# A change to a kernel

A Trainium2 kernel in raw Bass for eight cores. Each change is traced through the code before it is run; then its result is given, and at the end why.

## The inputs

From the reference program:

~~~python
D_MODEL = 2048
BATCH = 1
SEQ = 512
DEPTH = 1
N_HEADS_A = 8
HEAD_DIM_A = 128
D_A = N_HEADS_A * HEAD_DIM_A
MOBA_BLOCK = 256
MOBA_TOPK = 3
Q_CHUNK = 32
N_BUCKETS = 32
MAX_DISTANCE = 128
N_HEADS_B = 8
QK_DIM_B = 128
V_DIM_B = 128
D_B_QK = N_HEADS_B * QK_DIM_B
D_B = N_HEADS_B * V_DIM_B
RET_CHUNK = 128
ROT_BASE = 10000.0
D_PLE = 256
EPS = 1e-6
SPLIT_SIZES = (D_A, D_A, D_A, D_A, D_B_QK, D_B_QK, D_B, D_B, D_MODEL, D_MODEL)
D_IN = sum(SPLIT_SIZES)
kernel_name = 'hybrid_moba_retention_gated_block'
_drawn_inputs = setup_inputs
def setup_inputs(seed: int = 0) -> dict:
    key = jax.random.key(seed)
    ks = jax.random.split(key, 13)
    f32 = jnp.float32
    nrm = lambda k, shape, s: jax.random.normal(k, shape, f32) * s
    return {
        'x': nrm(ks[0], (BATCH, SEQ, D_MODEL), 1.0),
        'p': nrm(ks[1], (DEPTH, BATCH, SEQ, D_PLE), 1.0),
        'g_mix': 1.0 + nrm(ks[2], (DEPTH, D_MODEL), 0.02),
        'w_in': nrm(ks[3], (DEPTH, D_MODEL, D_IN), D_MODEL ** -0.5),
        'w_a': nrm(ks[4], (DEPTH, D_A, D_MODEL), D_A ** -0.5),
        'w_b': nrm(ks[5], (DEPTH, D_B, D_MODEL), D_B ** -0.5),
        'w_out': nrm(ks[6], (DEPTH, D_MODEL, D_MODEL), D_MODEL ** -0.5),
        'g_ple': 1.0 + nrm(ks[7], (DEPTH, D_MODEL), 0.02),
        'w_ple_gate': nrm(ks[8], (DEPTH, D_MODEL, D_MODEL), D_MODEL ** -0.5),
        'w_ple_proj': nrm(ks[9], (DEPTH, D_PLE, D_MODEL), D_PLE ** -0.5),
        'rel_bias': nrm(ks[10], (N_BUCKETS, N_HEADS_A), 0.5),
        'g_final': 1.0 + nrm(ks[11], (D_MODEL,), 0.02),
    }
def setup_inputs(seed=0):
    import zlib
    import numpy as np
    out = dict(_drawn_inputs(seed))
    spreads = {}
    factors = {'g_mix': 4.705, 'g_ple': 8.0, 'rel_bias': 3.112, 'g_final': 2.905}
    for name, (base, spread) in spreads.items():
        noise = np.random.default_rng([zlib.crc32(name.encode()), seed]).standard_normal(out[name].shape)
        drawn = base * np.exp(spread * noise) if base else spread * noise
        out[name] = __import__('jax').numpy.asarray(drawn.astype(out[name].dtype))
    for name, factor in factors.items():
        out[name] = (out[name] * factor).astype(out[name].dtype)
    return out
~~~

## The kernel

This version passes the check below. Parts that the changes do not touch are left out, as marked.

~~~python
from contextlib import ExitStack
import numpy as np
import concourse.bass as bass
from concourse import mybir
CORES = 8
P = 128
S, D = 512, 2048
NH, DH = 8, 128
D_A = NH * DH
D_PLE = 256
EPS = 1e-6
BUCKETS, MAX_DISTANCE = 32, 128
BLOCK = 256
ROT_BASE = 10000.0
MASK = -1.0e30
BIG = 1.0e38
KT = D // P
TT = S // P
OWN = S // CORES
PER = OWN // TT
CH = 512
STEP = 2 * CH
PAIRS = NH // 2
CHUNKS = KT // 2
REV = S + PER
WIDTH = [(TT - kt) * P for kt in range(TT)]
SEEN = [sum(WIDTH[:kt]) for kt in range(TT + 1)]
F32, F32R = mybir.dt.float32, mybir.dt.float32r
ACT = mybir.ActivationFunctionType
ALU = mybir.AluOpType
AX = mybir.AxisListType
COPY = ACT.Copy
SCALE = float(DH) ** -0.5
UNITS = [("q_b", "h", KT), ("q_a", "h", KT), ("z_b", "h", KT), ("z_a", "h", KT), ("g_b0", "h", KT), ("g_b1", "h", KT),
         ("g_a0", "h", KT), ("g_a1", "h", KT), ("ple0", "p", 2), ("ple1", "p", 2), ("b0", "y_b", NH), ("b1", "y_b", NH),
         ("a0", "y_a", NH), ("a1", "y_a", NH), ("out0", "m", KT), ("out1", "m", KT), ("gate0", "x1", KT),
         ("gate1", "x1", KT)]
UNIT = {name: i for i, (name, *_) in enumerate(UNITS)}
ACC = {"q_b": 4, "q_a": 5, "z_b": 4, "z_a": 5, "g_b0": 4, "g_b1": 4, "g_a0": 4, "g_a1": 4, "ple0": 4, "ple1": 4, "b0": 4,
       "b1": 5, "a0": 0, "a1": 2, "out0": 4, "out1": 5, "gate0": 0, "gate1": 3}
TURN_BANK, SCORE_BANK, FOLD_BANK, MEAN_BANK = 6, 7, 5, 2
Y_BANK = 7, 1
RING = 9
HIS = 3
CTX_RING = 3
X_SLOTS, EXTRA_SLOTS = 16, 4
LONG = {"own": 0.87, "keys": 5.45, "fold": 0.87, "fold_turn": 0.45, "scores_a": 3.5, "ctx": 1.75, "val": 0.87,
        "unit_turn": 0.45, "scores_b": 0.87, "turn_p": 0.45, "turn_a": 0.4, "x_rms": 1.7, "y_turn": 0.45}
BLOCK_LONG = 1.52
BLOCKS = "own", "keys", "fold", "val", "xT", "xn"
LEAD = 4.0
SPLIT_AHEAD = 4
class Plan:
    def __init__(self):
        self.entries, self.due = [], []
        self.pe, self.dma, self.s = 9.0, 3.0, 0
        self.own = []
        self.hold = False
    def emit(self, kind, *rest):
        if kind in BLOCKS:
            self.entries.append((kind, self.s) + rest)
            self.s += 1
            self.dma += BLOCK_LONG
        else:
            self.entries.append((kind,) + rest)
        self.pe += LONG.get(kind, 0.0)
    def flush(self, everything=False):
        while self.due and (everything or self.due[0][0] <= self.pe):
            self.emit(*self.due.pop(0)[1])
    def job(self, delay, *entry):
        self.due.append((self.pe + delay, entry))
        self.due.sort(key=lambda d: d[0])
    def step(self, kind, *rest):
        self.emit(kind, *rest)
        self.hold = False
        self.flush()
    def split(self, *block):
        at, passed = len(self.entries), 0
        while at and self.entries[at - 1][0] not in ("keys", "x_square", "split") and passed < SPLIT_AHEAD:
            at -= 1
            passed += self.entries[at][0] in BLOCKS
        self.entries.insert(at, ("split",) + block)
    def want(self, *names):
        for name in names:
            self.own += [(UNIT[name], k) for k in range(UNITS[UNIT[name]][2])]
    def own_step(self):
        u, k = self.own.pop(0)
        self.emit("own", u, k)
        self.flush()
        name, _, steps = UNITS[u]
        if k == steps - 1:
            self.hold = True
            self.job(0.1, "unit_out", u)
            if name[:2] == "q_" or name[0] == "a" or name[:3] == "out":
                self.job(1.4, "unit_turn", u)
                self.job(2.0, "unit_in", u)
            if name[:4] == "gate":
                self.job(1.0, "unit_in", u)
    def fill(self, most=99, least=0):
        n = 0
        while self.own and n < most and (n < least or (not self.hold and self.dma + BLOCK_LONG <= self.pe - LEAD)):
            self.own_step()
            n += 1
def make_plan():
    plan = Plan()
    step, job, fill = plan.step, plan.job, plan.fill
    plan.emit("load", "gains")
    plan.want("q_b", "q_a", "z_b", "z_a", "g_b0", "g_b1", "g_a0", "g_a1", "ple0", "ple1")
    for k in range(CHUNKS):
        plan.split("xT", k)
        plan.split("keys", 0, k)
        plan.emit("xT", k)
        step("keys", 0, k)
        plan.emit("x_square", k)
        if k == 0:
            for name in ("x_f", "eyes", "x_tok"):
                plan.emit("load", name)
            plan.dma += 3.0
            job(0.0, "own_scale")
            job(3.0, "own_rms")
        if k == 3:
            plan.emit("load", "bias")
            plan.emit("load", "turn")
            plan.dma += 2.0
            job(0.0, "bias_row")
        if k == 5:
            plan.emit("load", "decay")
            plan.dma += 3.0
        if k:
            fill()
    job(3.0, "x_rms")
    for j in range(4):
        job(0.0, "k_turn", 0, j)
        job(2.0 + 0.1 * j, "k_sum", 0, j)
    fill(least=6)
    plan.flush()
    for k in range(CHUNKS):
        plan.split("keys", 1, k)
        step("keys", 1, k)
        if k == 1:
            for i in range(2):
                at = 7.0 * i + 4.0
                for delay, name in ((0.0, "scores_b"), (1.2, "decay"), (2.4, "turn_b"), (3.4, "p_b")):
                    job(at + delay, name, i)
        if k == 5:
            plan.emit("load", "bias_table")
        fill()
    for j in range(4):
        job(0.0, "k_turn", 1, j)
        job(2.0 + 0.1 * j, "k_sum", 1, j)
    for i in range(2):
        at = 7.0 * i + 10.0
        for delay, name in ((0.0, "scores_b"), (1.2, "decay"), (2.4, "turn_b"), (3.4, "p_b")):
            job(at + delay, name, 2 + i)
    def context(n):
        step("ctx", n)
        plan.emit("ctx_out", n)
    def turn(c, g):
        plan.emit("fold_turn", c, g)
        plan.emit("fold_in", c, g)
    def fold(c, g):
        step("fold", c, g)
        plan.emit("fold_out", c, g)
    values = []
    def value():
        if values:
            step("val", values.pop(0))
    def scores(c):
        plan.emit("xn", c)
        step("scores_a", c)
        plan.emit("split", "xn", c)
    d = 0
    for c in range(CHUNKS):
        fold(c, 0)
        fill(most=1, least=1)
        value()
        fill(least=1)
        fold(c, 1)
        fill(most=2)
        value()
        fill(least=0 if c else 1)
        turn(c, 0)
        if c >= 4:
            context(d)
            values.append(d)
        if c:
            scores(c - 1)
        else:
            fill(least=1)
        turn(c, 1)
        if c >= 4:
            context(d + 1)
            values.append(d + 1)
            d += 2
    fill(most=1, least=1)
    value()
    fill(least=1)
    value()
    context(d)
    values.append(d)
    scores(CHUNKS - 1)
    for b in range(TT):
        at = 3.2 * b
        for delay, name in ((0.0, "soft"), (2.6, "exp"), (3.4, "norm"), (5.4, "turn_a"), (6.2, "p_a")):
            job(at + delay, name, b)
    context(d + 1)
    values.append(d + 1)
    d += 2
    for d in range(d, 2 * KT, 2):
        fill(most=1, least=1)
        value()
        fill(least=1)
        value()
        if d == KT:
            job(0.3, "y_out", 0)
            job(3.0, "y_turn", 0)
            job(3.6, "y_in", 0)
            plan.flush(everything=True)
        if d == KT + 4:
            plan.want("b0", "b1")
            plan.emit("load", "g_rows")
        fill()
        context(d)
        context(d + 1)
        values += [d, d + 1]
    fill(most=1, least=1)
    value()
    fill(most=1, least=1)
    value()
    job(0.3, "y_out", 1)
    job(1.4, "y_turn", 1)
    job(2.0, "y_in", 1)
    while plan.own:
        plan.own_step()
    plan.flush(everything=True)
    plan.want("a0", "a1")
    while plan.own:
        plan.own_step()
    for name in ("out", "gate"):
        pair = UNIT[name + "0"], UNIT[name + "1"]
        plan.own = [(u, k) for half in range(2) for u in pair for k in range(half * KT // 2, (half + 1) * KT // 2)]
        if name == "gate":
            job(2.5, "x1_rms")
        while plan.own:
            plan.own_step()
    plan.flush(everything=True)
    plan.emit("finish")
    return plan.entries
PLAN = make_plan()
STREAM = [e for e in PLAN if e[0] in BLOCKS]
WEIGHTS = [e for e in STREAM if e[0] not in ("xT", "xn")]
W_OF = {(e[0],) + e[2:]: w for w, e in enumerate(WEIGHTS)}
S_OF = {(e[0],) + e[2:]: e[1] for e in STREAM}
SPLIT_OF = {e[1:]: n for n, e in enumerate(e for e in PLAN if e[0] == "split")}
RING_SLOT = X_SLOTS
HI_SLOT = RING_SLOT + RING
EXTRA_SLOT = HI_SLOT + HIS
SLOTS = EXTRA_SLOT + EXTRA_SLOTS
def share_slots():
    lands, highs = {}, {}
    free = [(RING_SLOT + i, None) for i in range(RING)]
    high = [(HI_SLOT + i, None) for i in range(HIS)]
    queue = list(range(len(STREAM)))
    def give():
        while free and queue:
            lands[queue.pop(0)] = free.pop(0)
    splits_left = 2 * CHUNKS
    for e in PLAN:
        give()
        if e[0] == "split" and S_OF[e[1:]] not in lands:
            raise ValueError(f"{e} comes before a slot for its block")
        if e[0] == "split" and e[1] == "keys":
            highs[S_OF[e[1:]]] = high.pop(0)
            splits_left -= 1
        if e[0] in ("own", "fold", "val", "keys"):
            former = "step", W_OF[(e[0],) + e[2:]]
            free.append((lands[e[1]][0], former))
            if e[0] == "keys":
                (high if len(high) < splits_left else free).append((highs[e[1]][0], former))
        elif e[0] == "split" and e[1] in ("xT", "xn"):
            free.append((lands[S_OF[e[1:]]][0], (e[1], e[2])))
        elif e[0] == "scores_a" and e[1] == CHUNKS - 1:
            free += [(EXTRA_SLOT + i, ("scores_a", e[1])) for i in range(EXTRA_SLOTS)]
        elif e[0] == "ctx" and e[1] >= KT and e[1] % 2:
            i = (e[1] - KT) // 2
            free += [(i, ("ctx", e[1])), (CHUNKS + i, ("ctx", e[1]))]
    give()
    return lands, highs
LANDS, HIGHS = share_slots()
def own_positions(core):
    i, tile = np.arange(OWN) // TT, np.arange(OWN) % TT
    return P * (TT - 1 - tile) + PER * core + PER - 1 - i
def shape_constants(core):
    f = np.float32
    pos = own_positions(core)
    dist = int(pos[0]) - np.arange(REV)
    n = np.maximum(dist, 0)
    exact = BUCKETS // 2
    large = exact + (np.log(np.maximum(n, 1).astype(f) / f(exact)) / f(np.log(MAX_DISTANCE / exact))
                     * f(BUCKETS - exact)).astype(np.int32)
    bucket = np.where(n < exact, n, np.minimum(large, BUCKETS - 1))
    onehot = ((np.arange(BUCKETS)[:, None] == bucket[None]) & (dist >= 0)[None]).astype(f)
    mask = np.broadcast_to(np.where(dist >= 0, f(0), f(MASK)), (NH, REV)).astype(f)
    theta = (f(1) / (f(ROT_BASE) ** np.linspace(0, 1, DH // 2, dtype=f))).astype(f)
    ang = (np.arange(S, dtype=f)[:, None] * theta[None]).astype(f).T
    cos, sin = np.cos(ang).astype(f), np.sin(ang).astype(f)
    cos, sin = np.concatenate([cos, cos]), np.concatenate([-sin, sin])
    gamma = 1.0 - 2.0 ** (-5.0 - np.arange(NH))
    diff = pos[:, None] - np.arange(S)[None, :]
    decay = np.where(diff >= 0, gamma[:, None, None] ** np.maximum(diff, 0), 0.0).astype(f)
    decay = decay.reshape(PAIRS, P, S).transpose(1, 0, 2)
    eye, own = np.eye(P, dtype=f), np.eye(OWN, dtype=f)
    turn = np.stack([cos, sin], axis=1)
    eyes = np.concatenate([eye, np.tile(own, (2, 2))], axis=1)
    return {"c_onehot": onehot, "c_mask": mask, "c_turn": turn, "c_turn_own": np.ascontiguousarray(turn[:, :, pos]),
            "c_decay": np.ascontiguousarray(decay), "c_eyes": eyes}
def hybrid_block(nc, w_stream, x_t, x_n, x_f, x_tok, p_own, gains, g_final, rel_bias, c_onehot, c_mask, c_turn, c_turn_own,
                 c_decay, c_eyes, out):
    bias_row = nc.dram_tensor("bias_row", [NH, REV], F32)
    top = [(nc.sbuf_base + 31) // 32 * 32]
    def place(name, shape, dt=F32):
        offset = top[0]
        top[0] += (4 * int(np.prod(shape[1:])) + 31) // 32 * 32
        assert top[0] <= nc.sbuf_usable_end, (name, top[0], nc.sbuf_usable_end)
        return nc.alloc_sbuf_tensor_at(name, shape, dt, offset=offset), offset
    def overlay(base, size):
        used = [0]
        def put(name, shape, dt=F32):
            offset = base + used[0]
            used[0] += 4 * int(np.prod(shape[1:]))
            assert used[0] <= size, (name, used[0], size)
            return nc.alloc_sbuf_tensor_at(name, shape, dt, offset=offset)
        return put
    KIB = 1024
# ... lines 335 to 342 left out
    over_slots, over_raw = overlay(x_at, 4 * STEP * SLOTS), overlay(x_at, 4 * STEP * SLOTS)
    slots = [over_slots(f"slot{i}", [P, STEP], F32R) for i in range(SLOTS)]
    raw = [over_raw(f"raw{i}", [P, STEP]) for i in range(SLOTS)]
    k_rot, k_at = place("k_rot", [P, 4, S])
# ... lines 347 to 413 left out
    with ExitStack() as ctx:
        bank = [ctx.enter_context(nc.psum_tensor(f"bank{i}", [P, CH], F32)) for i in range(8)]
        key_banks, turn_bank, score_bank, fold_bank = bank[0:4], bank[TURN_BANK], bank[SCORE_BANK], bank[FOLD_BANK]
        moba = bank[0][:, :], bank[1][:, 0:WIDTH[1]], bank[2][:, 0:WIDTH[2]], bank[1][:, WIDTH[1]:CH]
        def sem(name):
            return ctx.enter_context(nc.semaphore(name))
        raw_landed = {slot: sem(f"raw_landed{slot}") for slot in sorted({slot for slot, _ in LANDS.values()})}
        gains_landed, own_landed, row_landed = sem("gains_landed"), sem("own_landed"), sem("row_landed")
        eyes_landed, bias_in_landed, turn_landed = sem("eyes_landed"), sem("bias_in_landed"), sem("turn_landed")
# ... lines 423 to 439 left out
        fold_out_done, fold_turned, qk_hi_ready, qk_lo_ready = (sem("fold_out_done"), sem("fold_turned"), sem("qk_hi_ready"),
                                                                sem("qk_lo_ready"))
        scores_a_done, scaled, gate_summed = sem("scores_a_done"), sem("scaled"), sem("gate_summed")
        gate_finite, cap_ready, biased, max_ready = sem("gate_finite"), sem("cap_ready"), sem("biased"), sem("max_ready")
        exp_done, row_inv_ready, probs_a_ready, p_a_turned = (sem("exp_done"), sem("row_inv_ready"), sem("probs_a_ready"),
                                                              sem("p_a_turned"))
        pA_hi_ready, pA_lo_ready = sem("pA_hi_ready"), sem("pA_lo_ready")
        ctx_done, ctx_ready = sem("ctx_done"), sem("ctx_ready")
        y_squared, y_root, y_inv_ready = sem("y_squared"), sem("y_root"), sem("y_inv_ready")
        y_gated, y_normed, y_turned, y_ready = sem("y_gated"), sem("y_normed"), sem("y_turned"), sem("y_ready")
        b_gated, a_gated, merged_ready, m_ready = sem("b_gated"), sem("a_gated"), sem("merged_ready"), sem("m_ready")
        x1_ready, x1_squared, x1_f_ready = sem("x1_ready"), sem("x1_squared"), sem("x1_f_ready")
        x1_summed, x1_root, inv1_ready, inv1_half_ready = (sem("x1_summed"), sem("x1_root"), sem("inv1_ready"),
                                                           sem("inv1_half_ready"))
        gate_tanh, gate_added, x2_ready, x2_squared, x2_scaled = (sem("gate_tanh"), sem("gate_added"), sem("x2_ready"),
                                                                  sem("x2_squared"), sem("x2_scaled"))
        x2_summed, x2_root, inv2_ready, result_ready = sem("x2_summed"), sem("x2_root"), sem("inv2_ready"), sem("result_ready")
        out_stored = sem("out_stored")
        block = ctx.enter_context(nc.Block())
        def blocks(tile):
            return tile.rearrange("p (b t) -> p b t", t=OWN)
        def tiles(row):
            return row.rearrange("p (j c) -> p j c", c=P)
        def per_token(row):
            return row.unsqueeze(1).broadcast_to([P, NH, OWN])
        def raw_of(s):
            return raw[LANDS[s][0]][:, :]
        def landing(s):
            slot = LANDS[s][0]
            return raw_landed[slot], 16 * sum(LANDS[t][0] == slot for t in range(s + 1))
        def raw_wait(eng, s):
            semaphore, value = landing(s)
            eng.wait_ge(semaphore, value)
        def acc_of(unit):
            return bank[ACC[UNITS[unit][0]]]
        emptied = {"q_b": (nat_ready, 1), "q_a": (nat_ready, 2), "z_b": (z_ready, 1), "z_a": (z_ready, 2),
                   "g_b0": (g_ready, 1), "g_b1": (g_ready, 2), "g_a0": (g_ready, 3), "g_a1": (g_ready, 4),
                   "ple0": (ple_ready, 1), "ple1": (ple_ready, 2), "b0": (b_gated, 1), "b1": (b_gated, 2),
                   "a0": (a_gated, 1), "a1": (a_gated, 2), "out0": (x1_ready, 1), "out1": (x1_ready, 2)}
        def unit_done(eng, unit):
            eng.wait_ge(step_done, W_OF["own", unit, UNITS[unit][2] - 1] + 1)
        def context_bank(n):
            return bank[3 if n % 2 == 0 or n < KT // 2 else FOLD_BANK if n < KT else 0]
        turn_units = [e[1] for e in PLAN if e[0] == "unit_turn"]
        def parts_of(kind, *rest):
            if kind == "xT":
                k = rest[0]
                return [t[:, 2 * k:2 * k + 2, :].rearrange("p k n -> p (k n)") for t in (xT_hi, xT_lo)]
            if kind == "xn":
                k = rest[0]
                return [t[:, 2 * k:2 * k + 2, :, :].rearrange("p k t n -> p (k t n)") for t in (xn_hi, xn_lo)]
            s = S_OF[(kind,) + rest]
            return slots[HIGHS[s][0]][:, :], slots[LANDS[s][0]][:, :]
        def pB_part(weights, kt, pair):
            n = TT - kt
            part = weights[:, SEEN[kt]:SEEN[kt] + n * P].rearrange("p (b h t) -> p h b t", b=n, h=NH)
            return part[:, 2 * pair:2 * pair + 2, :, :]
        def turned_pair(kt):
            n = TT - kt
            part = score_bank[:, kt * P:(kt + 1) * P].rearrange("p (h t b) -> p h b t", h=2, b=TT)
            return part[:, :, 0:n, :]
        turned_fold = turn_bank[:, :].rearrange("p (f n b) -> p f b n", f=2, b=TT)
        def by_block(folded, c, g):
            half = CH // TT // 2
            return folded[:, c % 2, :, :].rearrange("p f (b n) -> p f b n", b=TT)[:, :, :, g * half:(g + 1) * half]
        def pA_part(weights, kt, b):
            return weights[:, SEEN[kt] + b * P:SEEN[kt] + (b + 1) * P]
        @block.sync
        def _(sp):
            def slot_empty(former):
                if former is None:
                    return
                kind, i = former
                if kind == "step":
                    sp.wait_ge(step_done, i + 1)
                elif kind == "scores_a":
                    sp.wait_ge(scores_a_done, i + 1)
                elif kind == "ctx":
                    sp.wait_ge(ctx_done, i + 1)
                else:
                    sp.wait_ge(lo_ready, SPLIT_OF[kind, i] + 1)
                    if kind == "xT":
                        sp.wait_ge(x_squared, i + 1)
            w = 0
            for e in PLAN:
                kind = e[0]
                if kind in BLOCKS:
                    s = e[1]
                    slot_empty(LANDS[s][1])
                    if kind == "xT":
                        src = x_t[e[2]]
                    elif kind == "xn":
                        src = x_n[e[2]]
                    else:
                        src = w_stream[w]
                        w += 1
                    semaphore, _ = landing(s)
                    sp.dma_start(raw_of(s), src).then_inc(semaphore, 16)
                elif kind == "load":
                    what = e[1]
                    if what == "gains":
                        sp.dma_start(g_cols[:, :, :], gains).then_inc(gains_landed, 16)
                    elif what == "x_f":
                        sp.dma_start(h[:, :, :], x_f).then_inc(own_landed, 16)
                    elif what == "eyes":
                        sp.dma_start(eyes[:, :], c_eyes).then_inc(eyes_landed, 16)
                    elif what == "x_tok":
                        sp.dma_start(x_row[:, :, :], x_tok).then_inc(row_landed, 16)
                    elif what == "bias":
                        sp.dma_start(rel_sb[:, :], rel_bias).then_inc(bias_in_landed, 16)
                        sp.dma_start(onehot[:, :], c_onehot).then_inc(bias_in_landed, 16)
                        sp.dma_start(mask_row[:, :], c_mask).then_inc(bias_in_landed, 16)
                        sp.dma_start(p_sb[:, :, :], p_own).then_inc(p_landed, 16)
                    elif what == "turn":
# ... lines 554 to 573 left out
        def _(pool):
            pool.wait_ge(inv_x_ready, 1)
            pool.wait_ge(decay_landed, 16)
            for pair in range(PAIRS):
                for i in range(2):
                    if i:
                        pool.wait_ge(decay_scaled, 2 * pair + 1)
                    pool.tensor_tensor(decay[:, pair, :], decay[:, pair, :], inv_x[:, :], ALU.mult
                                       ).then_inc(decay_scaled, 1)
        @block.tensor
        def _(pe):
            def passes(acc, st_hi, st_lo, mv_hi, mv_lo, first, last):
                pe.matmul(acc, st_hi, mv_hi, start=first, stop=False)
                pe.matmul(acc, st_hi, mv_lo, start=False, stop=False)
                return pe.matmul(acc, st_lo, mv_hi, start=False, stop=last)
            def split_ready(*what):
                pe.wait_ge(hi_ready, SPLIT_OF[what] + 1)
                pe.wait_ge(lo_ready, SPLIT_OF[what] + 1)
            def halves(acc, st, left, right, first, last):
                pe.matmul(acc[0:OWN, :], st, left, start=first, stop=last)
                return pe.matmul(acc[OWN:P, :], st, right, start=first, stop=last)
            def key_bank_empty(n):
                pe.wait_ge(k_cos, n + 1)
                pe.wait_ge(k_swapped, 2 * (n + 1))
            def own_step(s, u, k):
                name, operand, steps = UNITS[u]
                if k == 0:
                    former = [other for other, *_ in UNITS[:u] if ACC[other] == ACC[name]]
                    if former:
                        pe.wait_ge(*emptied[former[-1]])
                    elif name == "q_a":
                        pe.wait_ge(bias_added, 2)
                    if name == "b1":
                        pe.wait_ge(ctx_ready, KT)
                    if name in ("a0", "gate1"):
                        pe.wait_ge(ctx_ready, 2 * KT)
                    if name == "a1":
                        pe.wait_ge(pA_lo_ready, TT)
                    if operand == "h":
                        pe.wait_ge(h_ready, 1)
                    elif operand == "p":
                        pe.wait_ge(p_landed, 16)
                    elif operand in ("y_a", "y_b"):
                        pe.wait_ge(y_ready, 1 if operand == "y_b" else 2)
                if operand == "m" and k in (0, KT // 2):
                    pe.wait_ge(m_ready, 1 if k == 0 else 2)
                if operand == "x1" and k in (0, KT // 2):
                    pe.wait_ge(x1_f_ready, 1 if k == 0 else 2)
                raw_wait(pe, s)
                st = {"h": h, "p": p_sb, "y_a": y_a, "y_b": y_b, "m": m_f, "x1": x1_f}[operand]
                halves(acc_of(u), st[:, k, :], raw_of(s)[:, 0:CH], raw_of(s)[:, CH:], k == 0, k == steps - 1
                       ).then_inc(step_done, 1)
            def keys_step(half, k):
                split_ready("xT", k)
                split_ready("keys", half, k)
                hi, lo = parts_of("keys", half, k)
                for kk in range(2):
                    for j in range(4):
                        if k == 0 and kk == 0 and half:
                            key_bank_empty(j)
                        cols = slice(kk * CH + j * DH, kk * CH + (j + 1) * DH)
                        mm = passes(key_banks[j][:, :], hi[:, cols], lo[:, cols],
                                    xT_hi[:, 2 * k + kk, :], xT_lo[:, 2 * k + kk, :],
                                    k == 0 and kk == 0, k == CHUNKS - 1 and kk == 1)
                mm.then_inc(step_done, 1)
            def fold_step(s, c, g):
# ... lines 640 to 653 left out
            def scores_a_step(c):
                pe.wait_ge(qk_lo_ready, 2 * (c + 1))
                if c == 0:
                    key_bank_empty(7)
                for f in range(2):
                    ft = 2 * c + f
                    hi, lo = tiles(qk_hi[:, c % 2, f, :]), tiles(qk_lo[:, c % 2, f, :])
                    for b in range(TT):
                        w = WIDTH[b]
                        mm = passes(moba[b], hi[:, b, :], lo[:, b, :], xT_hi[:, ft, 0:w], xT_lo[:, ft, 0:w],
                                    ft == 0 and b < 3, ft == KT - 1 and b != 1)
                mm.then_inc(scores_a_done, 1)
            def ctx_bank(n):
                return context_bank(n)
            def ctx_step(n):
                br, d = divmod(n, KT)
                if d == 0:
                    if br == 0:
                        pe.wait_ge(pB_lo_ready, PAIRS)
                    else:
                        pe.wait_ge(pA_lo_ready, TT)
                if br == 0 and d % 2 == 0:
                    split_ready("xn", d // 2)
                if ctx_bank(n) is fold_bank:
                    pe.wait_ge(fold_out_done, 2 * CHUNKS)
# ... lines 679 to 687 left out
            def val_step(s, n):
                br, d = divmod(n, KT)
                pe.wait_ge(ctx_ready, n + 1)
                if d == 0:
                    if br == 0:
                        pe.wait_ge(pB_lo_ready, PAIRS)
                    else:
                        pe.wait_ge(pA_lo_ready, TT)
                raw_wait(pe, s)
                acc = bank[Y_BANK[br]]
                for i in range(PAIRS):
                    for w in range(2):
                        head = 2 * i + w
                        mm = pe.matmul(acc[w * OWN:(w + 1) * OWN, i * P:(i + 1) * P], ctx_sb[:, n % CTX_RING, head * OWN:(head + 1) * OWN],
                                       raw_of(s)[:, head * DH:(head + 1) * DH], start=d == 0 and i == 0,
                                       stop=d == KT - 1 and i == PAIRS - 1)
                mm.then_inc(step_done, 1)
            def turn_row(row):
                for j in range(4):
                    mm = pe.transpose(turn_bank[:, j * P:(j + 1) * P], row[:, j * P:(j + 1) * P], ident)
                return mm
            pe.wait_ge(consts_set, 2)
            for e in PLAN:
                kind = e[0]
                if kind == "own":
                    own_step(*e[1:])
                elif kind == "keys":
                    keys_step(*e[2:])
                elif kind == "fold":
                    fold_step(*e[1:])
                elif kind == "val":
                    val_step(*e[1:])
                elif kind == "scores_a":
                    scores_a_step(e[1])
                elif kind == "ctx":
                    ctx_step(e[1])
                elif kind == "own_rms":
                    pe.wait_ge(own_squared, 1)
                    pe.wait_ge(eyes_landed, 16)
                    pe.matmul(turn_bank[:, 0:1], join, own_ss[:, :], start=True, stop=True).then_inc(own_summed, 1)
                elif kind == "bias_row":
                    pe.wait_ge(bias_in_landed, 48)
                    for i in range(2):
                        part = slice(i * REV // 2, (i + 1) * REV // 2)
                        acc = (score_bank, bank[ACC["q_a"]])[i]
                        pe.matmul(acc[0:NH, 0:REV // 2], rel_sb[:, :], onehot[:, part], start=True, stop=True
                                  ).then_inc(bias_mm, 1)
                elif kind == "x_rms":
                    pe.wait_ge(x_summed, CHUNKS - 1)
                    pe.wait_ge(bias_added, 1)
# ... lines 738 to 740 left out
                    mm.then_inc(x_mean_done, 1)
                elif kind == "scores_b":
                    pair = e[1]
                    pe.wait_ge(q_rotated, 1)
# ... lines 745 to 749 left out
                    for w in range(2):
                        mm = pe.matmul(score_bank[w * OWN:(w + 1) * OWN, :], q_b[:, 2 * pair + w, :],
                                       k_rot[:, (2 * pair + w) % 4, :], start=True, stop=True)
                    mm.then_inc(scores_b_done, 1)
                elif kind == "turn_b":
                    pe.wait_ge(probs_b_ready, e[1] + 1)
                    for kt in range(TT):
                        mm = pe.transpose(score_bank[:, kt * P:(kt + 1) * P], probs[:, kt * P:(kt + 1) * P], ident)
                    mm.then_inc(p_b_turned, 1)
                elif kind == "fold_turn":
                    n = 2 * e[1] + e[2]
                    pe.wait_ge(fold_out_done, n + 1)
                    if n:
                        pe.wait_ge(qk_lo_ready, n)
                    else:
                        pe.wait_ge(q_a_ready, 1)
                        pe.wait_ge(q_rotated, 1)
                    for f in range(2):
                        for i in range(2):
                            to, of = (2 * f + i) * P, (2 * i + f) * P
                            mm = pe.transpose(turn_bank[:, to:to + P], nat[:, n % 2, of:of + P], ident)
                    mm.then_inc(fold_turned, 1)
                elif kind == "turn_a":
                    b = e[1]
                    pe.wait_ge(probs_a_ready, b + 1)
                    for kt in range(TT - b):
                        mm = pe.transpose(moba[b][:, kt * P:(kt + 1) * P], probs_a[:, SEEN[b] + kt * P:SEEN[b] + (kt + 1) * P],
                                          ident)
                    mm.then_inc(p_a_turned, 1)
                elif kind == "y_turn":
                    br = e[1]
                    if br == 0:
                        pe.wait_ge(qk_lo_ready, 2 * CHUNKS)
                        pe.wait_ge(y_normed, 1)
                    else:
                        pe.wait_ge(y_ready, 1)
                        pe.wait_ge(y_gated, 2)
                    turn_row(y_row).then_inc(y_turned, 1)
                elif kind == "unit_turn":
                    u = e[1]
                    name = UNITS[u][0]
                    n = turn_units.index(u)
                    if name in ("q_b", "q_a"):
                        pe.wait_ge(nat_ready, n + 1)
# ... lines 794 to 830 left out
        def _(act):
            act.wait_ge(consts_set, 2)
            act.activation(root_warm[:, :], eps_col[:, :], ACT.Square)
            for e in PLAN:
                kind = e[0]
                if kind == "split":
# ... lines 837 to 839 left out
                    raw_wait(act, s)
                    if what[0] == "xT":
                        i = what[1]
                        act.wait_ge(gains_landed, 16)
# ... lines 844 to 847 left out
                    else:
                        if what[0] == "xn":
                            act.wait_ge(scores_a_done, what[1] + 1)
                        elif HIGHS[s][1] is not None:
                            act.wait_ge(step_done, HIGHS[s][1][1] + 1)
                        act.activation(hi, raw_of(s), COPY).then_inc(hi_ready, 1)
                elif kind == "x_square":
                    i = e[1]
                    if i >= 3:
                        act.wait_ge(x_summed, i - 2)
                    raw_wait(act, S_OF["xT", i])
                    act.activation(x_sq[:, 1 + i % 2 if i else 0, :], raw_of(S_OF["xT", i]), ACT.Square).then_inc(x_squared, 1)
                elif kind == "own_scale":
                    act.wait_ge(row_landed, 16)
# ... lines 862 to 866 left out
                elif kind == "bias_row":
                    act.wait_ge(bias_added, 2)
                    act.dma_start(bias_row[:, :], bias_vec[:, :]).then_inc(bias_stored, 16)
                elif kind == "x_rms":
                    act.wait_ge(x_mean_done, 1)
                    act.activation(inv_x[:, :], score_bank[:, :], ACT.Sqrt, bias=eps_col[:, :], scale=1.0 / D
                                   ).then_inc(x_root, 1)
                elif kind == "unit_out":
# ... lines 875 to 898 left out
                    elif name[:4] == "gate":
# ... lines 900 to 903 left out
                        if i:
                            act.activation(root_warm[:, :], eps_col[:, :], ACT.Sqrt)
                elif kind == "unit_in":
                    u = e[1]
                    name = UNITS[u][0]
                    if name in ("q_b", "q_a"):
# ... lines 910 to 912 left out
                        else:
                            act.wait_ge(q_cos, 1)
                            for to, at in ((0, 64), (64, 0)):
                                act.activation(q_swap[to:to + 64, :, :], blocks(turn_bank[at:at + 64, :]), COPY
                                               ).then_inc(q_swapped, 1)
                    elif name in ("a0", "a1"):
# ... lines 919 to 926 left out
                elif kind == "k_turn":
# ... lines 928 to 931 left out
                    act.wait_ge(k_cos, n + 1)
                    for to, at in ((0, 64), (64, 0)):
                        act.activation(k_swap[to:to + 64, j, :], key_banks[j][at:at + 64, :], COPY).then_inc(k_swapped, 1)
                elif kind == "p_b":
                    pair = e[1]
# ... lines 937 to 942 left out
                elif kind == "fold_out":
                    n = 2 * e[1] + e[2]
                    act.wait_ge(step_done, W_OF[("fold",) + e[1:]] + 1)
                    if n >= 2:
                        act.wait_ge(fold_turned, n - 1)
                    act.activation(nat[:, n % 2, :], fold_bank[:, :], COPY).then_inc(fold_out_done, 1)
                elif kind == "fold_in":
# ... lines 950 to 954 left out
                    act.activation(by_block(qk_hi, c, g), turned_fold, COPY).then_inc(qk_hi_ready, 1)
                elif kind == "exp":
                    b = e[1]
                    act.wait_ge(max_ready, b + 1)
                    part = probs_a[:, SEEN[b]:SEEN[b + 1]]
                    act.activation(part, part, ACT.Exp, bias=neg_max[:, b:b + 1], accum_out=row_sum[:, b:b + 1]
                                   ).then_inc(exp_done, 1)
                elif kind == "p_a":
                    b = e[1]
                    act.wait_ge(p_a_turned, b + 1)
# ... lines 965 to 967 left out
                elif kind == "ctx_out":
                    n = e[1]
                    act.wait_ge(ctx_done, n + 1)
                    if n >= CTX_RING:
                        act.wait_ge(step_done, W_OF["val", n - CTX_RING] + 1)
                    acc = context_bank(n)
                    act.activation(ctx_sb[:, n % CTX_RING, :].rearrange("p (n b) -> p n b", b=TT),
                                   acc[:, :].rearrange("p (b n) -> p n b", b=TT), COPY, scale=gmix_col[:, n % KT:n % KT + 1]
                                   ).then_inc(ctx_ready, 1)
                elif kind == "y_out":
                    if e[1] == 0:
                        act.wait_ge(step_done, W_OF["val", KT - 1] + 1)
                        act.wait_ge(probs_a_ready, TT)
                        act.wait_ge(p_a_turned, TT)
# ... lines 982 to 1001 left out
        def _(dve):
            dve.memset(eps_col[:, :], EPS).then_inc(consts_set, 1)
            dve.memset(ones[:, :], 1.0).then_inc(consts_set, 1)
            for e in PLAN:
# ... lines 1006 to 1115 left out
                elif kind == "k_turn":
                    half, j = e[1:]
                    dve.wait_ge(step_done, W_OF["keys", half, CHUNKS - 1] + 1)
                    dve.wait_ge(turn_landed, 32)
                    if half:
# ... lines 1121 to 1150 left out
                elif kind == "soft":
# ... lines 1152 to 1154 left out
                    if b == 0:
                        dve.wait_ge(scores_a_done, CHUNKS)
                        dve.wait_ge(table_landed, 16 * NH)
                        dve.wait_ge(probs_b_ready, PAIRS)
                    dve.tensor_tensor(part, moba[b], inv_x[:, 0:w], ALU.mult).then_inc(scaled, 1)
                    dve.wait_ge(scaled, b + 1)
                    if b < 2:
                        dve.tensor_reduce(gate_sum[:, :], part[:, 0:BLOCK], AX.X, ALU.add).then_inc(gate_summed, 1)
# ... lines 1163 to 1172 left out
                    else:
                        dve.tensor_tensor(part, part, rel, ALU.add).then_inc(biased, 1)
                        dve.wait_ge(biased, b + 3)
                    dve.tensor_reduce(neg_max[:, b:b + 1], part, AX.X, ALU.max, negate=True).then_inc(max_ready, 1)
                elif kind == "norm":
                    b = e[1]
# ... lines 1179 to 1184 left out
                elif kind == "p_a":
                    b = e[1]
                    dve.wait_ge(pA_hi_ready, b + 1)
                    for kt in range(TT - b):
                        done = dve.tensor_tensor(pA_part(pA_lo, kt, b), moba[b][:, kt * P:(kt + 1) * P],
                                                 pA_part(pA_hi, kt, b).bitcast(F32), ALU.subtract)
                    done.then_inc(pA_lo_ready, 1)
                elif kind == "y_out":
                    br = e[1]
                    dve.wait_ge(step_done, W_OF["val", br * KT + KT - 1] + 1)
                    dve.wait_ge(z_ready, 2)
                    dve.wait_ge(y_turned if br else y_squared, 1)
# ... lines 1197 to 1218 left out
def own_columns(w):
    return w.reshape(P, 4, 2, P).transpose(0, 2, 1, 3).reshape(P, STEP)
def stream_blocks(w_in, w_a, w_b, w_out, w_pg, w_pp):
    at = {name: i * D_A for i, name in enumerate(["q_a", "k_a", "v_a", "z_a", "q_b", "k_b", "v_b", "z_b"])}
# ... lines 1223 to 1252 left out
def to_rows(x):
    return np.ascontiguousarray(x.reshape(OWN, 2, 4, 2, P).transpose(3, 0, 1, 2, 4).reshape(P, 2, CH))
def unpack(rows):
    return rows.reshape(2, OWN, 2, 4, P).transpose(1, 2, 3, 0, 4).reshape(OWN, D)
def kernel(**inputs):
# ... lines 1258 to 1272 left out
    for core in range(CORES):
# ... lines 1274 to 1282 left out
    args = {name: nc.dram_tensor(f"in_{name}", a.shape, F32, kind="ExternalInput").ap() for name, a in maps[0].items()}
    out = nc.dram_tensor("out", [P, 2, CH], F32, kind="ExternalOutput").ap()
# ... lines 1285 to 1288 left out
    for core in range(CORES):
# ... lines 1290 to 1292 left out
~~~

## The check

Each version is built for the chip and then run in the instruction-level simulator with its race detector on. The run must end, and the outputs must be finite and agree with the reference within bounds. A version can fail by a data race, a semaphore race, a deadlock, NaN or inf, wrong values, a read of memory that it has not written, or a refusal by the build. The simulator fills memory that was never written with NaN and refuses most reads of bytes that still belong to an earlier tile.

## Change 1, to the kernel above

~~~diff
--- before.py
+++ after.py
@@ -44,18 +44,22 @@
 HIS = 3
 CTX_RING = 3
 X_SLOTS, EXTRA_SLOTS = 16, 4
-LONG = {"own": 0.87, "keys": 5.45, "fold": 0.87, "fold_turn": 0.45, "scores_a": 3.5, "ctx": 1.75, "val": 0.87,
-        "unit_turn": 0.45, "scores_b": 0.87, "turn_p": 0.45, "turn_a": 0.4, "x_rms": 1.7, "y_turn": 0.45}
-BLOCK_LONG = 1.52
+LONG = {"own": 0.87, "keys": 5.6, "fold": 0.9, "fold_turn": 0.6, "scores_a": 3.85, "ctx": 2.0, "val": 0.9,
+        "unit_turn": 0.65, "scores_b": 1.0, "turn_b": 0.6, "turn_a": 0.55, "x_rms": 2.0, "y_turn": 0.6}
+DRAWN_OUT, DRAWN_OUT_END = 1.06, 180.0
+BLOCK_LONG = 1.53
 BLOCKS = "own", "keys", "fold", "val", "xT", "xn"
 LEAD = 4.0
 SPLIT_AHEAD = 4
+BLOCK_AHEAD = 3
+SOFT = (0.0, 3.4, 4.2, 8.0, 8.7), (3.0, 6.2, 7.0, 10.6, 11.2), (5.6, 8.6, 9.4, 12.6, 13.1), (7.6, 10.4, 11.2, 14.4, 14.9)
+KEPT = 6
 class Plan:
     def __init__(self):
         self.entries, self.due = [], []
         self.pe, self.dma, self.s = 9.0, 3.0, 0
         self.own = []
-        self.hold = False
+        self.hold, self.keep = False, 0
     def emit(self, kind, *rest):
         if kind in BLOCKS:
             self.entries.append((kind, self.s) + rest)
@@ -63,7 +67,7 @@
             self.dma += BLOCK_LONG
         else:
             self.entries.append((kind,) + rest)
-        self.pe += LONG.get(kind, 0.0)
+        self.pe += LONG.get(kind, 0.0) * (DRAWN_OUT if self.pe < DRAWN_OUT_END else 1.0)
     def flush(self, everything=False):
         while self.due and (everything or self.due[0][0] <= self.pe):
             self.emit(*self.due.pop(0)[1])
@@ -92,13 +96,14 @@
             self.hold = True
             self.job(0.1, "unit_out", u)
             if name[:2] == "q_" or name[0] == "a" or name[:3] == "out":
-                self.job(1.4, "unit_turn", u)
-                self.job(2.0, "unit_in", u)
+                late = 1.6 if name[:2] == "q_" else 0.0
+                self.job(1.4 + late, "unit_turn", u)
+                self.job(2.0 + late, "unit_in", u)
             if name[:4] == "gate":
                 self.job(1.0, "unit_in", u)
     def fill(self, most=99, least=0):
         n = 0
-        while self.own and n < most and (n < least or (not self.hold and self.dma + BLOCK_LONG <= self.pe - LEAD)):
+        while len(self.own) > self.keep and n < most and (n < least or (not self.hold and self.dma + BLOCK_LONG <= self.pe - LEAD)):
             self.own_step()
             n += 1
 def make_plan():
@@ -128,7 +133,7 @@
             plan.dma += 3.0
         if k:
             fill()
-    job(3.0, "x_rms")
+    job(5.0, "x_rms")
     for j in range(4):
         job(0.0, "k_turn", 0, j)
         job(2.0 + 0.1 * j, "k_sum", 0, j)
@@ -200,9 +205,8 @@
     values.append(d)
     scores(CHUNKS - 1)
     for b in range(TT):
-        at = 3.2 * b
-        for delay, name in ((0.0, "soft"), (2.6, "exp"), (3.4, "norm"), (5.4, "turn_a"), (6.2, "p_a")):
-            job(at + delay, name, b)
+        for at, name in zip(SOFT[b], ("soft", "exp", "norm", "turn_a", "p_a")):
+            job(at, name, b)
     context(d + 1)
     values.append(d + 1)
     d += 2
@@ -212,12 +216,13 @@
         fill(least=1)
         value()
         if d == KT:
+            assert ("p_a", TT - 1) in plan.entries
             job(0.3, "y_out", 0)
-            job(3.0, "y_turn", 0)
-            job(3.6, "y_in", 0)
-            plan.flush(everything=True)
+            job(7.0, "y_turn", 0)
+            job(7.6, "y_in", 0)
         if d == KT + 4:
             plan.want("b0", "b1")
+            plan.keep = KEPT
             plan.emit("load", "g_rows")
         fill()
         context(d)
@@ -227,8 +232,8 @@
     value()
     fill(most=1, least=1)
     value()
-    job(0.3, "y_out", 1)
-    job(1.4, "y_turn", 1)
+    job(0.1, "y_out", 1)
+    job(1.2, "y_turn", 1)
     job(2.0, "y_in", 1)
     while plan.own:
         plan.own_step()
@@ -246,7 +251,17 @@
     plan.flush(everything=True)
     plan.emit("finish")
     return plan.entries
+def queue_order(plan):
+    order = []
+    for e in plan:
+        if e[0] in BLOCKS or e[0] == "load":
+            at, passed = len(order), 0
+            while e[0] in ("xT", "keys", "xn") and at and order[at - 1][0] == "own" and passed < BLOCK_AHEAD:
+                at, passed = at - 1, passed + 1
+            order.insert(at, e)
+    return order
 PLAN = make_plan()
+QUEUE = queue_order(PLAN)
 STREAM = [e for e in PLAN if e[0] in BLOCKS]
 WEIGHTS = [e for e in STREAM if e[0] not in ("xT", "xn")]
 W_OF = {(e[0],) + e[2:]: w for w, e in enumerate(WEIGHTS)}
@@ -260,7 +275,7 @@
     lands, highs = {}, {}
     free = [(RING_SLOT + i, None) for i in range(RING)]
     high = [(HI_SLOT + i, None) for i in range(HIS)]
-    queue = list(range(len(STREAM)))
+    queue = [e[1] for e in QUEUE if e[0] in BLOCKS]
     def give():
         while free and queue:
             lands[queue.pop(0)] = free.pop(0)
@@ -287,6 +302,8 @@
     give()
     return lands, highs
 LANDS, HIGHS = share_slots()
+LANDINGS = {s: 1 + sum(LANDS[t][0] == LANDS[s][0] for t in before) for before, s in
+            ((order[:i], s) for order in [[e[1] for e in QUEUE if e[0] in BLOCKS]] for i, s in enumerate(order))}
 def own_positions(core):
     i, tile = np.arange(OWN) // TT, np.arange(OWN) % TT
     return P * (TT - 1 - tile) + PER * core + PER - 1 - i
@@ -465,8 +482,7 @@
         def raw_of(s):
             return raw[LANDS[s][0]][:, :]
         def landing(s):
-            slot = LANDS[s][0]
-            return raw_landed[slot], 16 * sum(LANDS[t][0] == slot for t in range(s + 1))
+            return raw_landed[LANDS[s][0]], 16 * LANDINGS[s]
         def raw_wait(eng, s):
             semaphore, value = landing(s)
             eng.wait_ge(semaphore, value)
@@ -520,8 +536,7 @@
                     sp.wait_ge(lo_ready, SPLIT_OF[kind, i] + 1)
                     if kind == "xT":
                         sp.wait_ge(x_squared, i + 1)
-            w = 0
-            for e in PLAN:
+            for e in QUEUE:
                 kind = e[0]
                 if kind in BLOCKS:
                     s = e[1]
@@ -531,8 +546,7 @@
                     elif kind == "xn":
                         src = x_n[e[2]]
                     else:
-                        src = w_stream[w]
-                        w += 1
+                        src = w_stream[W_OF[(kind,) + e[2:]]]
                     semaphore, _ = landing(s)
                     sp.dma_start(raw_of(s), src).then_inc(semaphore, 16)
                 elif kind == "load":
@@ -772,6 +786,10 @@
                 elif kind == "turn_a":
                     b = e[1]
                     pe.wait_ge(probs_a_ready, b + 1)
+                    if b == 1:
+                        pe.wait_ge(scaled, TT)
+                    elif b == 3:
+                        pe.wait_ge(pA_lo_ready, 2)
                     for kt in range(TT - b):
                         mm = pe.transpose(moba[b][:, kt * P:(kt + 1) * P], probs_a[:, SEEN[b] + kt * P:SEEN[b] + (kt + 1) * P],
                                           ident)
~~~

### Trace

1. The diff in order.
- `LONG`, `BLOCK_LONG`, `DRAWN_OUT`: scheduler estimates only; they move entries within `PLAN`.
- `BLOCK_AHEAD`, `SOFT`, `KEPT`, `keep`: new scheduler constants.
- `own_step`: `q_b`/`q_a` `unit_turn` and `unit_in` come 1.6 later.
- `fill`: leaves `keep` own steps undone.
- `x_rms`: delay 3.0 becomes 5.0 (`score_bank`, `inv_x`).
- `SOFT`: new times for soft/exp/norm/turn_a/p_a (banks 0, 1, 2).
- `d == KT`: an assert; `y_turn`/`y_in` later; the full flush removed.
- `KEPT` is set at `KT + 4`; `y_out`/`y_turn` 1 come earlier.
- `queue_order`, `QUEUE`: DMA order differs from `PLAN`; `share_slots`, `LANDINGS`, `landing`, the sync loop and the `w_stream` index follow it.
- `turn_a`: waits `scaled >= 4` for b=1 and `pA_lo_ready >= 2` for b=3.

2. Which bytes does each reordered DMA fetch? The counter `w` is replaced by `w_stream[W_OF[(kind,) + e[2:]]]`. `W_OF` numbers `WEIGHTS` in `PLAN` order, the order the old counter followed. The tuple ("own", s, u, k) gives key ("own", u, k), so each block keeps its source.

3. Do the landing counts match the increments? `LANDINGS[s]` is 1 plus the earlier queue blocks sharing the slot. `share_slots` pops the same queue order, and the sync loop issues in it. The k-th DMA into a slot is therefore awaited at 16·k. A reissue waits for `former`, whose step itself waited on the previous landing, so two DMAs never fill one semaphore together. This closes.

4. Can the new queue order deadlock? `share_slots` walks `PLAN` and looks up `lands[e[1]]` when a block is used, so a block whose slot frees too late would raise at build. Sample: four owns before xT and keys. xT passes three owns, then keys passes the same three, giving own1, xT, keys, own2, own3, own4. At the split, nine ring slots cover these six and three more, so neither the lookup nor the `ValueError` trips.

5. One release is later than its bookkeeping: an xT slot is freed at its split, yet `slot_empty` also waits `x_squared >= i + 1`, after `keys 0,i`. Could the block taking that slot be needed before `x_square i`? Between them stand at most four owns, xT and keys: six queue places. The taker is beyond the nine occupied places. `split` also stops at `x_square`, so the next pair's splits come after it. No cycle.

6. Are loads overtaken? `queue_order` moves a block only past "own", so a load keeps its place among the blocks around it. `QUEUE` holds only blocks and loads; any other kind served by the sync loop would be dropped. The tail (554 to 573) is left out, including any final store, and is not guessed at.

7. Plan start, by hand. After k=0, pe is 14.94 and dma 9.06. At k=1 they are 20.87 and 12.12, and six owns fit; k=2 adds five, k=3 one, k=4 four, which ends `q_b` at 16. Its turn is due about 56.4, and `keys 0,5` brings pe to 59.4, so it is emitted there. `q_a` ends around the forced `fill(least=6)` or soon after, and eight long `keys` steps precede the first fold. `fold_turn 0`, waiting on `q_a_ready`, has its producer earlier. Six owns are about 5.5, so `x_rms` at 5.0 is out before half 1 and `scores_b 0`.

8. Softmax order from `SOFT`: soft0, soft1, exp0, norm0, soft2, exp1, norm1, soft3, turn_a0, exp2, p_a0, norm2, exp3, turn_a1, p_a1, norm3, turn_a2, p_a2, turn_a3, p_a3. Each kind runs b=0..3, so counts such as `probs_a_ready >= b + 1` name the right tile. turn_a1 needs four `scaled` increments; soft3 precedes it on the vector queue. turn_a3 needs p_a1, also earlier. No wait points forward among the printed lines.

9. Bank 1 holds `moba[1]` (columns 0:384) and `moba[3]` (384:512). The Trainium skill's PSUM page says any two engines on one bank and quadrant collide, even at disjoint columns. turn_a1 writes while soft3 might read: `pe.wait_ge(scaled, TT)` closes it. turn_a3 writes while p_a1 might read: the vector subtraction follows `pA_hi_ready`, and `pe.wait_ge(pA_lo_ready, 2)` covers both readers. Banks 0 and 2 hold one tile each, guarded by `probs_a_ready`. The later `val` in bank 1 and `ctx` in bank 0 wait `pA_lo_ready >= TT`.

10. Does the new assert hold, and is the removed flush needed? From the jobs to `d == KT`: context 9 is 2.0, then three rounds of two vals and two contexts at 5.8 each, 19.4 in all before any factor. The last p_a is due at 14.9, so it is present. `y_out 0` comes after val 15, popped in this round. `y_turn 0` is due 7.0 later: contexts 16 and 17 (4.0), two vals (1.8) and context 18 (2.0) reach 7.8, which also covers `y_in` at 7.6. `b0` is wanted only at `KT + 4`, so its `y_ready` producer is ahead of it.

11. `KEPT = 6` leaves six `b1` steps after the last val, about 5.2, covering `y_turn 1` at 1.2 and `y_in` at 2.0. `y_turn 1` waits on `y_gated` 2 and `y_ready` 1, both ahead. `b1` writes bank 5 after `ctx_ready >= KT`; `b_gated` order is kept.

12. No printed line shows a fault. The riskiest new access is turn_a3's write to bank 1 beside p_a1's reads, closed by `pe.wait_ge(pA_lo_ready, 2)`; next is the shuffled slot reuse, closed by `LANDINGS` and `slot_empty`. Overlays and waits in omitted lines leave some doubt. The version is expected to pass.

Verdict before the run: it passes the check (chance of passing: 82 in 100).

### Result

The version passed the check. It also gave the right result on a Trainium2 chip.

## Why change 1 passed

A near version failed with a data race:

~~~text
PsumBankConflict: PSUM bank conflict (core 0): PE WRITE(bank1) and the earlier DVE READ(bank1) both use PSUM bank 1, partitions 0-31, and nothing orders them: the earlier instruction is DVE instruction #144 and engine PE is only synchronized with DVE instructions through #143.
Prior Instruction I-4113 : DVE TensorTensor out=[dt.float32@probs_a_133_set+1152:[[1280, 128], [1, 128]]] in=[dt.float32@bank1_set+384:[[512, 128], [1, 128]], dt.float32@inv_x_151_set:[[512, 128], [1, 128]]] op=AluOpType.mult  update:S[scaled]++1
[cut]
~~~

From that version to this one:

~~~diff
--- before.py
+++ after.py
@@ -787,4 +787,8 @@
                     b = e[1]
                     pe.wait_ge(probs_a_ready, b + 1)
+                    if b == 1:
+                        pe.wait_ge(scaled, TT)
+                    elif b == 3:
+                        pe.wait_ge(pA_lo_ready, 2)
                     for kt in range(TT - b):
                         mm = pe.transpose(moba[b][:, kt * P:(kt + 1) * P], probs_a[:, SEEN[b] + kt * P:SEEN[b] + (kt + 1) * P],
~~~

The tightest place is bank 1, which holds two tiles: `bank[1][:, 0:WIDTH[1]]` is `moba[1]`, and `bank[1][:, WIDTH[1]:CH]`, columns 384 to 511, is `moba[3]`. The rule comes from the Trainium skill's PSUM page and the message: two engines may not use one bank and quadrant unordered, even at disjoint columns.

`SOFT` puts soft3 at 7.6, after norm1 at 7.0, and turn_a1 at 10.6. The existing wait, `probs_a_ready >= 2`, is met by norm1, so it says nothing of soft3's later read. `pe.wait_ge(scaled, TT)` does, since soft3's multiply makes the fourth `scaled` increment.

The near version lacks both added waits. Its message names that multiply: a read at `bank1_set+384`, output at `probs_a` +1152, which is SEEN[3], updating `scaled`. PE was ordered only through DVE #143, not #144. The PE instruction is cut, but by elimination it is turn_a1: turn_a3 waits for norm3, which follows soft3 on the vector queue, and the later `val` steps in bank 1 wait for `pA_lo_ready >= TT`.

The first kernel had no such wait, but soft3 (9.6) followed p_a1 (9.4) on the vector queue, and p_a1 waits on `pA_hi_ready`, which follows turn_a1.

The other added wait, `pA_lo_ready >= 2` for turn_a3, duplicates an order: turn_a3 needs four `probs_a_ready` counts, and norm3 follows p_a1 on the vector queue. A version without it alone was not run.

The trace in hindsight. The forecast was right. Step 9 decided it: soft3's read against turn_a1's write in bank 1, closed by `pe.wait_ge(scaled, TT)`, the pair the near version's run points to.

Step 12 is false in "The riskiest new access is turn_a3's write to bank 1 beside p_a1's reads": the read that failed is soft3's, and turn_a3 was already behind p_a1 through `probs_a_ready >= 4`, since p_a1 and norm3 both fall at 11.2 and the stable sort keeps p_a1 first. Step 9's "turn_a3 writes while p_a1 might read" is false for the same reason.

The recounted plan numbers hold: six, five, one and four owns, 56.4, 7.8 and 5.2. Step 10's "19.4 in all" is short: vals 14 and 15, 1.8 more, also come before the assert, so the assert has more room than stated. Steps 4 and 5 argued slot reuse from a sample and a bound; the passing build and run settle that doubt.

To carry over. When a schedule change moves a vector read relative to a matmul-engine write, list every tile in the same PSUM bank and check that each read is ordered either before or after the write, disjoint columns included.
